# A change to a kernel

A Trainium2 kernel in raw Bass. Each change is traced through the code before it is run; then its result is given, and at the end why.

## The inputs

From the reference program:

~~~python
D_MODEL = 1024
BATCH = 1
SEQ = 256
DEPTH = 2
CHUNK = 64
GDN_HEADS = 8
GDN_DK = 128
GDN_DV = 128
GDN_CONV = 4
GDN_QK = GDN_HEADS * GDN_DK
GDN_V = GDN_HEADS * GDN_DV
GDN_IN = 2 * GDN_QK + 2 * GDN_V + 2 * GDN_HEADS
GDN_DT_MIN = 1e-3
GDN_DT_MAX = 1e-1
S5_GROUP = 16
S5_GROUPS = D_MODEL // S5_GROUP
S5_STATE = 64
S5_DT_MIN = 1e-3
S5_DT_MAX = 1e-1
D_FF = 11 * D_MODEL // 4
N_EXPERTS = 8
TOP_K = 2
D_FF_EXPERT = D_FF // 2
N_EVEN = (DEPTH + 1) // 2
N_ODD = DEPTH // 2
ALPHA = (2 * DEPTH) ** 0.25
BETA_INIT = (8 * DEPTH) ** -0.25
LN_EPS = 1e-5
NORM_EPS = 1e-6
DEPTH_2 = 1
PLE_DIM = 256
CONV_WIDTH = D_MODEL // 2
CONV_HEADS = 8
CONV_K = 3
SGU_WIDTH = D_MODEL // 2
SGU_HEADS = 8
SGU_HEAD_DIM = SGU_WIDTH // SGU_HEADS
CHUNK_2 = 128
MIX_WIDTH = CONV_WIDTH + SGU_WIDTH
IN_PROJ_WIDTH = 3 * CONV_WIDTH + 2 * SGU_WIDTH
N_GROUPS = 4
EXPERTS_PER_GROUP = 8
TOP_K_INNER = 2
D_EXPERT = D_MODEL // 2
EPS = 1e-6
_drawn_inputs = setup_inputs
def setup_inputs(seed=0):
    out = dict(first_inputs(seed))
    for name, value in second_inputs(seed + 1).items():
        if name != "x":
            out[name + "_2"] = value
    return out
def setup_inputs(seed=0):
    import zlib
    import numpy as np
    out = dict(_drawn_inputs(seed))
    spreads = {}
    factors = {'gdn_norm_g': 2.873,
     's5_lam_re': 8.0,
     's5_b_re': 3.083,
     's5_c_re': 3.142,
     'moe_b_router': 8.0,
     'g_sgu_2': 3.185,
     'b_group_2': 6.615,
     'b_router_2': 3.582,
     'g_ple_2': 7.891}
    for name, (base, spread) in spreads.items():
        noise = np.random.default_rng([zlib.crc32(name.encode()), seed]).standard_normal(out[name].shape)
        drawn = base * np.exp(spread * noise) if base else spread * noise
        out[name] = jnp.asarray(drawn.astype(out[name].dtype))
    for name, factor in factors.items():
        out[name] = (out[name] * factor).astype(out[name].dtype)
    return out
~~~

## The kernel

This version passes the check below. Parts that the changes do not touch are left out, as marked.

~~~python
from contextlib import ExitStack
from typing import NamedTuple
import numpy as np
import concourse.bass as bass
from concourse import mybir
F32 = mybir.dt.float32
F32R = mybir.dt.float32r
I32 = mybir.dt.int32
U32 = mybir.dt.uint32
ALU = mybir.AluOpType
ACT = mybir.ActivationFunctionType
AX = mybir.AxisListType
P = 128
SEQ, D = 256, 1024
HALVES, DC = SEQ // P, D // P
# ... lines 16 to 21 left out
PAIRS = S5_GROUPS // 2
STEP = 2
NSTEP = SEQ // STEP
FF_E = 1408
FF_BLOCKS = (4, 4, 3)
EXPERTS, SLOTS1 = 8, 128
# ... lines 28 to 34 left out
UNIT = 4096
# ... lines 36 to 45 left out
        self.sem, self.n = sem, 0
# ... lines 47 to 50 left out
def program(nc, I, out, upto="all"):
    ctx = ExitStack()
    with ctx:
# ... lines 54 to 56 left out
        def sem(name):
            if name not in sems:
                sems[name] = ctx.enter_context(nc.semaphore(name))
            return sems[name]
        xres = sb("xres", [P, HALVES, D])
        consts = sb("consts", [P, 2, P])
        ident, iota = consts[:, 0, :], consts[:, 1, :]
        front = sb("front", [P, UNIT])
        early = front[:, UNIT - 16 * P:].rearrange("p (i c) -> p i c", i=16)
        (cum, negm, blk, first64, last64, before, ones, upto_t, blk32, half_mask, lvl4, lvl5,
# ... lines 67 to 71 left out
        psum = ctx.enter_context(nc.psum_tensor("psum", [P, 8, 512], F32))
        bank = [psum[:, i, :] for i in range(8)]
# ... lines 74 to 107 left out
        s5_d = cs(DC)
        ln_cols = cs(2, DC)
        w_ln = cs(2, DC, EXPERTS)
        sums_ln = cs(2, EXPERTS)
        idx_u = sb("idx_u", [P, HALVES, 8], U32)
        w_r1, b_r1 = cs(DC, EXPERTS), cs(EXPERTS)
# ... lines 114 to 117 left out
        with nc.sbuf_tensor("sb_ring", [P, RING, UNIT], F32) as ring, \
                nc.sbuf_tensor("sb_xT", [P, DC, SEQ], F32) as xT, \
                nc.sbuf_tensor("sb_lnp", [P, 2, D], F32) as lnp, \
                nc.sbuf_tensor("sb_work", [P, WORK], F32) as work:
            pass
        ring_r = sb("ring_r", [P, RING, UNIT], F32R)
        xT_r = sb("xT_r", [P, DC, SEQ], F32R)
        lnp_r = sb("lnp_r", [P, 2, D], F32R)
        with nc.sbuf_tensor("sb_below_k0", [P, K0_AT], F32), \
                nc.sbuf_tensor("sb_k0_r", [P, D], F32R) as k0_r, \
                nc.sbuf_tensor("sb_below_ffn", [P, FFN_R_AT - K0_AT - D], F32), \
                nc.sbuf_tensor("sb_ffn_r", [P, 3 * D + 2 * SEQ], F32R) as ffn_r:
            pass
        with nc.sbuf_tensor("sb_below_gx", [P, GX_AT], F32), \
                nc.sbuf_tensor("sb_gx_r", [P, 4 * D], F32R) as gx_r, \
                nc.sbuf_tensor("sb_below_gw", [P, GW_AT - GX_AT - 4 * D], F32), \
                nc.sbuf_tensor("sb_gw_r", [P, 3, D], F32R) as gw_r:
# ... lines 135 to 162 left out
        with nc.sbuf_tensor("sb_spare", [P, UNIT], F32) as spare:
# ... lines 164 to 174 left out
        x1_high = xT_r.rearrange("p k t -> p (k t)").rearrange("p (h d) -> p h d", h=HALVES)
# ... lines 176 to 184 left out
        def phase_end(eng, n):
            eng.drain().then_inc(sem("phase_done"), 1)
            eng.wait_ge(sem("phase_done"), phase(n))
        def mm(o, lhsT, rhs, start=True, stop=True, **kw):
            return nc.tensor.matmul(o, lhsT, rhs, start=start, stop=stop, **kw)
        TSTAGE = {0: 0, 1: 1, 2: 2, 4: 3, 5: 4, 6: 5}
        D_S5IN, D_GLU, D_WIN2, D_WOUT2, D_PLE, D_END = 0, 8, 24, 44, 52, 60
        WOUT2_ORDER = ((0, 0), (0, 1), (1, 0), (1, 1), (0, 2), (0, 3), (1, 2), (1, 3))
        def dn_place(p):
            if p < D_GLU:
                return U_S5IN + p // 4, p % 4
            if p < D_WIN2:
                return U_GLU + (p - D_GLU) // 4, p % 4
# ... lines 198 to 203 left out
        def dn_columns(p):
            return p < D_GLU or D_WIN2 <= p < D_WIN2 + 12
        def dn_piece(tile, p):
            u, i = dn_place(p)
            if p < D_GLU:
# ... lines 209 to 211 left out
        def dn_buffer(p):
            t = s5_in_high if p < D_GLU else glu_high if p < D_WIN2 else mix_high if p < D_PLE else ple_high
            return t[:, p % 3, :].rearrange("p (k n) -> p k n", k=DC if dn_columns(p) else 2)
        def dn_high(act, p):
# ... lines 216 to 221 left out
            act.activation(dn_buffer(p), dn_piece(ring, p), ACT.Copy).then_inc(sem("dense_high"), 1)
        def dn_low(v, p):
            v.wait_ge(sem("dense_high"), p + 1)
            v.tensor_tensor(dn_piece(ring_r, p), dn_piece(ring, p), dn_buffer(p).bitcast(F32), ALU.subtract)\
             .then_inc(sem("dense_low"), 1)
# ... lines 227 to 295 left out
        def turn_half(pe, n, xn, h):
            for q in range(2):
                rows = max(m for m in ROWS_WRITTEN if m <= n)
                pe.wait_ge(sem("rows_normed"), rows_at(rows) + 2 * h + (q + 1 if rows < 4 else 2))
                for c in range(4):
                    ins = pe.transpose(turn_bank(n, h, q)[:, c * P:(c + 1) * P],
                                       xn[:, h, (4 * q + c) * P:(4 * q + c + 1) * P], ident)
                ins.then_inc(sem("turned"), 1)
        def turn_tensor(pe, n, xn):
            t = TSTAGE[n]
            for h in range(HALVES):
                if n > 0 or h > 0:
# ... lines 308 to 315 stand in the diff
                turn_half_evacuate(eng, n, gain, dst, h)
        def turn_half_evacuate(eng, n, gain, dst, h):
            t = TSTAGE[n]
            for q in range(2):
                eng.wait_ge(sem("turned"), 4 * t + 2 * h + q + 1)
                o = (xT if dst is None else dst)[:, 4 * q:4 * q + 4, h * P:(h + 1) * P]
                i = turn_bank(n, h, q)[:, :].rearrange("p (c t) -> p c t", c=4)
                if gain is None:
                    ins = eng.activation(o, i, ACT.Copy)
# ... lines 325 to 338 left out
        S = cw(HEADS, P)
# ... lines 340 to 373 left out
        def gd_high(act, s):
# ... lines 375 to 387 left out
            act.activation(gd_buffer(s), gd_piece(ring, s), ACT.Copy).then_inc(sem("gdn_high"), 1)
# ... lines 389 to 402 left out
        def head_sums(pe, e):
            pe.wait_ge(sem("sq_done"), e + 1)
            for h in range(HALVES):
                ins = mm(bank[7][:, 2 * HEADS * h + e:2 * HEADS * h + e + 1],
                         sq[e // HEADS][:, e % HEADS, h * P:(h + 1) * P], ones[:, 0:1])
            if e == 2 * HEADS - 1:
                ins.then_inc(sem("gates_ps"), 1)
        def awake(n, b):
            for _ in range(n):
                mm(bank[b][:, 0:P], ident, ident)
        def gdn_tensor(pe):
# ... lines 414 to 455 left out
            for G in range(NGRP):
# ... lines 457 to 461 left out
                for i in range(HD):
                    ins = pe.transpose(bank[4 + G % 2][:, i * P:(i + 1) * P], kT[:, h0 + i, h * P:(h + 1) * P], ident)
                ins.then_inc(sem("krows_ps"), 1)
                for i in range(HD):
                    ins = pe.transpose(bank[6 + G % 2][:, i * P:(i + 1) * P], vT[:, h0 + i, h * P:(h + 1) * P], ident)
                ins.then_inc(sem("vrows_ps"), 1)
            pe.wait_ge(sem("gates_vector"), 8)
            for G in range(NGRP):
# ... lines 470 to 477 left out
                for i in range(HD):
                    for r in CH:
                        mm(bank_own(3)[r, i, :], kbBo[:, HD * G + i, :], ident[:, r])
# ... lines 481 to 578 left out
            def turned_out(h):
                pe.wait_ge(sem("o_gated"), h + 1)
                for G in (2 * h, 2 * h + 1):
                    for i in range(HD):
                        ins = pe.transpose(bank[G][:, i * P:(i + 1) * P], o_rows[:, HD * G + i, :], ident)
# ... lines 584 to 598 left out
            awake(10, 4)
        def gdn_scalar(act):
            act.dma_start(conv_w, I["conv_w"]).then_inc(sem("first_loaded"), 16)
            act.wait_ge(sem("first_loaded"), 32)
            act.activation(gxh[:, :, :], xT[:, :, :], ACT.Copy).then_inc(sem("gdn_high"), 1)
# ... lines 604 to 638 left out
            for G in range(NGRP):
                act.wait_ge(sem("krows_ps"), G + 1)
                for i in range(HD):
                    h, e = G // 2, HD * (G % 2) + i
                    ins = act.activation(kd[:, HD * G + i, :], bank[4 + G % 2][:, i * P:(i + 1) * P], ACT.Copy,
                                         scale=kd_s[:, h, e:e + 1])
                ins.then_inc(sem("kd_done"), 1)
                act.wait_ge(sem("vrows_ps"), G + 1)
                for i in range(HD):
                    h, e = G // 2, HD * (G % 2) + i
                    ins = act.activation(vb[:, HD * G + i, :], bank[6 + G % 2][:, i * P:(i + 1) * P], ACT.Copy,
                                         scale=beta[:, h, e:e + 1])
# ... lines 651 to 654 left out
            for g in range(6 * NGRP):
# ... lines 656 to 658 left out
                act.activation(grp(Wo, g % NGRP), bank_own(g % 2), ACT.Copy).then_inc(sem("w_evac"), 1)
            for G in range(NGRP):
                act.wait_ge(sem("wt_ps"), G + 1)
                act.activation(grp(wT, G).rearrange("p i (c t) -> p c i t", c=2), wt_ps(G), ACT.Copy).then_inc(sem("wt_done"), 1)
# ... lines 663 to 682 left out
        def gdn_vector(v):
# ... lines 684 to 855 left out
            def x_low(h):
                for q in range(2):
                    o = (slice(None), slice(4 * q, 4 * q + 4), slice(h * P, (h + 1) * P))
                    v.wait_ge(sem("xT_ready"), 2 * h + q + 1)
                    v.tensor_tensor(xl[o], bank3(2 * h + q), xT_r[o].bitcast(F32), ALU.subtract).then_inc(sem("xl_ready"), 1)
# ... lines 861 to 885 left out
        k0 = fw(DC, P)
# ... lines 887 to 889 left out
        uT = fw(DC, SEQ)
        s5_hid = fw(DC, SEQ)
# ... lines 892 to 907 left out
        ff_silu = [s5_hid[:, 6 + i, :] for i in range(2)]
# ... lines 909 to 939 left out
        def ffn_tensor(pe):
            for s, (kind, b, c) in enumerate(FF_ORDER[:FF_LAST]):
# ... lines 942 to 955 left out
                else:
# ... lines 957 to 959 left out
                    for k in range(DC):
                        mm(o, wh_[:, k, :], xT_r[:, k, :], k == 0, False)
                        mm(o, wl_[:, k, :], xT_r[:, k, :], False, False)
# ... lines 963 to 979 left out
        def ffn_scalar(act):
            for s in range(FF_PIECES + 5):
                if s < FF_PIECES:
# ... lines 983 to 985 left out
                    act.activation(ff_buffer(s), ff_piece(ring, s), ACT.Copy).then_inc(sem("ffn_high"), 1)
# ... lines 987 to 993 left out
                if 0 <= s - 4 < FF_PIECES and FF_ORDER[s - 4][0] == "g":
# ... lines 995 to 999 left out
                    act.activation(ff_hh[:, f % 3, :], ff_silu[f % 2], ACT.Copy).then_inc(sem("ffn_hh"), 1)
# ... lines 1001 to 1006 left out
                if s == 8:
                    act.wait_ge(sem("s5_theta"), 1)
                    act.activation(sn, th, ACT.Sin).then_inc(sem("s5_polar"), 1)
                    act.activation(t0, th, ACT.Sin, scale=0.5).then_inc(sem("s5_polar"), 1)
# ... lines 1011 to 1014 left out
            turn_evacuate(act, 1, None, xT_r)
# ... lines 1016 to 1021 left out
        def ffn_vector(v):
# ... lines 1023 to 1038 left out
            for p in range(2):
                dn_low(v, D_S5IN + p)
# ... lines 1041 to 1047 left out
            for h in range(HALVES):
                for q in range(2):
                    o = (slice(None), slice(4 * q, 4 * q + 4), slice(h * P, (h + 1) * P))
                    v.wait_ge(sem("xT_ready"), 4 + 2 * h + q + 1)
                    v.tensor_tensor(s5_x_low[o], bank3(2 * h + q), xT_r[o].bitcast(F32), ALU.subtract)\
                     .then_inc(sem("xl_ready"), 1)
            dn_low(v, D_S5IN + 2)
# ... lines 1055 to 1060 left out
        def s5_prepare(v, s):
# ... lines 1062 to 1189 left out
                    turn(32, 16 * (i // 2), 16 * (i // 2) + 16, i % 2)
            if s == 49:
                square()
            for i in range(8):
                if s == (50, 52, 54, 56, 58, FF_PIECES + 5, FF_PIECES + 6, FF_PIECES + 7)[i]:
# ... lines 1195 to 1201 stand in the diff
        sums_T = work[:, SPLIT_AT:SPLIT_AT + DC * SEQ].rearrange("p (k t) -> p k t", k=DC)
        centred = work[:, XN_AT:XN_AT + 2 * D].rearrange("p (h d) -> p h d", h=HALVES)
        PQ = PAIRS // DC
        def s5_in():
            return psum[:, 2:2 + PQ, 0:2 * NSTEP].rearrange("p i (r t) -> p i r t", r=2)
        def own_step(pe):
            for q in range(DC):
                o = bank[6 + q // 4][:, (q % 4) * P:(q % 4 + 1) * P]
                def flat(t):
                    return t[:, PQ * q:PQ * (q + 1), :].rearrange("p a b -> p (a b)")
                mm(o, flat(bbar_r), flat(y0re), True, False)
# ... lines 1213 to 1219 stand in the diff
                dn_columns_tensor(pe, D_S5IN + c, bank[c % 2][:, 0:SEQ], xT_r, s5_x_low)
            def driven(q):
                pe.wait_ge(sem("s5_u_done"), q + 1)
                if q >= 1:
                    pe.wait_ge(sem("s5_pre"), q)
                for ri in range(2):
                    for s in range(STEP):
                        for i in range(PQ):
                            r = slice(32 * i, 32 * i + 32)
                            ins = mm(s5_in()[:, i, ri, :],
                                     bt[r, q, 2 * s + ri, :], uT[r, q, s::STEP], s == 0, s == STEP - 1)
                ins.then_inc(sem("s5_in_ps"), 1)
            def read_out(z):
# ... lines 1233 to 1241 stand in the diff
                    for i in range(PQ):
                        mm(yb[32 * i:32 * i + 32, :, 1], y0[:, PQ * z + i, :], hh[:, i, :], False, False, skip_group_check=True)
                    for i in range(PQ):
                        ins = mm(yb[32 * i:32 * i + 32, 1:, 0], y1[:, PQ * z + i, :], hh[:, i, 0:NSTEP - 1], False, True,
                                 skip_group_check=True)
                ins.then_inc(sem("s5_y_ps"), 1)
            projected(0)
            for q in range(3):
                projected(2 * q + 1)
# ... lines 1251 to 1265 stand in the diff
                    ins = pe.transpose(bank[2 * q + h][:, c * P:(c + 1) * P],
                                       xres[:, h, 512 * q + c * P:512 * q + (c + 1) * P], ident)
                ins.then_inc(sem("turned"), 1)
            def logits(h, q):
                pe.wait_ge(sem("xT_ready"), 4 * TSTAGE[2] + 2 * q + h + 1)
                for k in range(4 * q, 4 * q + 4):
                    ins = mm(bank[h][:, 0:EXPERTS], sums_T[:, k, h * P:(h + 1) * P], w_ln[:, 0, k, :], k == 0, k == DC - 1)
                if q == 1:
                    ins.then_inc(sem("logits_ps"), 1)
            def last_rows(h):
                t = slice(h * P, (h + 1) * P)
                for i in range(1, 4):
                    p = D_GLU + 12 + i
                    if h == 0:
                        pe.wait_ge(sem("dense_low"), p + 1)
                    wh_, wl_ = dn_buffer(p), dn_piece(ring_r, p)
                    for k in range(2):
                        kk = 2 * i + k
                        mm(bank[6 + h][:, :], xT_r[:, kk, t], wh_[:, k, :], False, False)
# ... lines 1285 to 1291 stand in the diff
                    dn_rows_tensor(pe, D_GLU + 4 * j + i, (bank[2 * j][:, :], bank[2 * j + 1][:, :]), xT_r, hid_low)
            last_rows(0)
            turned(0, 0)
            turned(1, 0)
            last_rows(1)
# ... lines 1297 to 1302 left out
            awake(6, 4)
        def s5_scalar(act):
            act.wait_ge(sem("xl_ready"), 8)
            load_norm(act, 2)
            for c in range(DC):
                if c + 3 < DC:
# ... lines 1309 to 1322 stand in the diff
                act.wait_ge(sem("dense_used"), D_GLU + (8, 14 + 2 * h)[j])
                if j > 0:
                    act.wait_ge(sem("glu_done"), h + 1)
                act.activation(glu_s[:, h, :], bank[4 * j + 2 + h][:, :], ACT.Sigmoid).then_inc(sem("glu_sig"), 1)
            def evacuated(h, q):
                act.wait_ge(sem("turned"), 4 * TSTAGE[2] + 2 * q + h + 1)
                act.activation(sums_T[:, 4 * q:4 * q + 4, h * P:(h + 1) * P], bank3(2 * q + h), ACT.Copy).then_inc(sem("xT_ready"), 1)
            for p in range(D_GLU + 8, D_GLU + 11):
# ... lines 1331 to 1333 left out
            for p in range(D_GLU + 11, D_WIN2):
# ... lines 1335 to 1345 left out
        def s5_vector(v):
            def turned_in(q):
                B = rotb[q % 2]
                v_re, v_im = s5_in()[:, :, 0, :], s5_in()[:, :, 1, :]
                cq, sq_ = cosT[:, PQ * q:PQ * (q + 1), :], sinT[:, PQ * q:PQ * (q + 1), :]
                v.wait_ge(sem("s5_in_ps"), q + 1)
                if q >= 2:
                    v.wait_ge(sem("s5_post"), q - 1)
# ... lines 1354 to 1360 stand in the diff
                v.tensor_tensor(B[:, 0], B[:, 0], B[:, 1], ALU.add)
                v.tensor_tensor(B[:, 2], B[:, 2], B[:, 3], ALU.subtract).then_inc(sem("s5_turned"), 1)
# ... lines 1363 to 1372 stand in the diff
                cq, sq_ = cosT[:, PQ * z:PQ * (z + 1), :], sinT[:, PQ * z:PQ * (z + 1), :]
                v.wait_ge(sem("s5_scan"), z + 1)
                if z >= 2:
                    v.wait_ge(sem("s5_y_ps"), z - 1)
                v.tensor_tensor(B[:, 4], B[:, 1], cq, ALU.mult)
                v.scalar_tensor_tensor(B[:, 5], B[:, 3], -1.0, sq_, ALU.mult, ALU.mult)
                v.tensor_tensor(B[:, 6], B[:, 1], sq_, ALU.mult)
                v.tensor_tensor(B[:, 7], B[:, 3], cq, ALU.mult).then_inc(sem("s5_post"), 1)
            dn_low(v, D_S5IN + 3)
            v.wait_ge(sem("router_loaded"), 80)
            for m in range(2):
                ins = v.tensor_tensor(w_ln[:, m, :, :], w_r1, bc(ln_cols[:, m, :], 2, EXPERTS), ALU.mult)
            ins.then_inc(sem("ln_scaled"), 1)
            for q in range(DC + 1):
                if q < DC:
                    turned_in(q)
# ... lines 1389 to 1398 stand in the diff
                    scanned(q - 1)
                if q == 2:
                    for i in range(2):
                        v.wait_ge(sem("k0_ps"), i + 1)
                        v.tensor_tensor(k0[:, 4 * i:4 * i + 4, :], bank[6 + i][:, :].rearrange("p (q c) -> p q c", q=4),
# ... lines 1404 to 1415 stand in the diff
            for p in range(D_GLU + 2, D_GLU + 11):
                dn_low(v, p)
            def summed(j, h):
                v.wait_ge(sem("glu_sig"), 2 * j + h + 1)
                v.tensor_tensor(glu_t, glu_s[:, h, :], bank[4 * j + h][:, :], ALU.mult).then_inc(sem("glu_done"), 1)
# ... lines 1421 to 1428 left out
            for h in range(HALVES):
                summed(0, h)
                moments(0, h)
                for p in ((D_GLU + 11, D_GLU + 12), (D_GLU + 13, D_GLU + 14, D_GLU + 15))[h]:
                    dn_low(v, p)
# ... lines 1434 to 1449 left out
                f = slice(512 * q, 512 * q + 512)
                v.scalar_tensor_tensor(xres[:, h, f], centred[:, h, f], rstd[:, h, :], lnp[:, 1, f], ALU.mult, ALU.add)\
                 .then_inc(sem("rows_normed"), 1)
        def hid_split(v, z):
# ... lines 1454 to 1465 stand in the diff
        sel = ew(HALVES, P)
        selg = ew(HALVES, P)
        selT = ew(SEQ)
        e_silu = [ew(512) for _ in range(2)]
# ... lines 1470 to 1485 left out
        mask1, comb1 = ew(HALVES, EXPERTS), ew(HALVES, EXPERTS)
        rank1 = ew(EXPERTS + 1, HALVES)
        gate1 = ew(EXPERTS + 1, HALVES)
# ... lines 1489 to 1492 left out
        def rank_tensor(pe, n, mask, ne):
            pe.wait_ge(sem("mask_ready"), 2 * n + 1)
            mm(bank[0][:, 0:ne], before, mask[:, 0, :])
            mm(bank[0][:, ne:2 * ne], ones, mask[:, 0, :], True, False)
            mm(bank[0][:, ne:2 * ne], before, mask[:, 1, :], False, True)
            mm(bank[1][:, 0:ne], ones, mask[:, 0, :], True, False)
            mm(bank[1][:, 0:ne], ones, mask[:, 1, :], False, True).then_inc(sem("rank_ps"), 1)
# ... lines 1500 to 1538 left out
        LAST_EXPERT = EXPERTS - 1
        def m1_pe_names(e):
# ... lines 1541 to 1543 left out
            if e == EXPERTS:
# ... lines 1545 to 1549 left out
        def m1_act_names(e):
# ... lines 1551 to 1553 left out
            if e == EXPERTS:
# ... lines 1555 to 1557 left out
        def m1_dve_names(e):
# ... lines 1559 to 1561 left out
            if e == EXPERTS:
# ... lines 1563 to 1566 left out
        def m1_counts(names_of):
            table, n = {}, 0
            for e in range(-1, EXPERTS + 1):
# ... lines 1570 to 1585 left out
        def split_high(act, e, i):
# ... lines 1587 to 1591 left out
            act.activation(wh[half_home(e, i)][:, 0:half_size(i)], half_raw(e, i), ACT.Copy).then_inc(sem("m1_high"), 1)
# ... lines 1593 to 1599 left out
        def moe1_tensor(pe):
            rank_tensor(pe, 0, mask1, EXPERTS)
# ... lines 1602 to 1610 left out
            def combine(last=False):
                for i in (0, 2, 1, 3) if last else range(4):
                    if last:
                        pe.wait_ge(dved, M1_DVE[EXPERTS, f"ol{i % 2}"])
# ... lines 1615 to 1636 left out
            def turn(e, b, o):
                pe.wait_ge(dved, M1_DVE[e, f"h{b}"])
                for c in range(FF_BLOCKS[b]):
                    ins = pe.transpose(o[:, c * P:(c + 1) * P], e_hid[:, c * P:(c + 1) * P], ident)
# ... lines 1641 to 1660 left out
            awake(16, 4)
# ... lines 1662 to 1665 left out
            for e in range(EXPERTS):
# ... lines 1667 to 1689 left out
                if even:
                    for o in range(2):
                        for h in range(HALVES):
                            ins = pe.transpose(bank[6][:, SEQ * o + P * h:SEQ * o + P * (h + 1)],
                                               sel_pair[:, h, P * o:P * (o + 1)].bitcast(F32), ident)
# ... lines 1695 to 1721 left out
        def moe1_scalar(act):
# ... lines 1723 to 1726 left out
            def gathered(e, i):
                act.wait_ge(ped, M1_PE[e, f"x{i}"])
                act.activation(xeh[:, 2 * i:2 * i + 2, :], pair_bank(i, e < 0).rearrange("p (k t) -> p k t", k=2), ACT.Copy)\
                   .then_inc(step, 1)
            def outputs(e):
                if e < EXPERTS:
                    act.wait_ge(ped, M1_PE[e - 1, "d2b"])
                for i in range(2):
                    if e == EXPERTS:
                        act.wait_ge(ped, M1_PE[LAST_EXPERT, ("d2a", "d2b")[i]])
                    act.activation(OUT_HIGH[(e - 1) % 2][:, 512 * i:512 * i + 512], bank[4 + i][:, :], ACT.Copy,
                                   scale=gate_slot[:, (e - 1) % 2:(e - 1) % 2 + 1]).then_inc(step, 1)
# ... lines 1739 to 1746 left out
            def turned(e, b):
                act.wait_ge(ped, M1_PE[e, f"t{b}"])
                act.activation(hth[:, b % 2, 0:FF_BLOCKS[b], :], bank3(6 if b == 0 else 7)[:, 0:FF_BLOCKS[b], :], ACT.Copy)\
                   .then_inc(step, 1)
            act.wait_ge(sem("logits_ps"), HALVES)
            for h in range(HALVES):
                act.wait_ge(sem("rows_normed"), rows_at(2) + 2 * h + 2)
                act.activation(x1_high[:, h, :], xres[:, h, :], ACT.Copy).then_inc(sem("rows_high"), 1)
# ... lines 1755 to 1759 left out
            for e in range(EXPERTS):
# ... lines 1761 to 1774 left out
                if even:
                    act.wait_ge(ped, M1_PE[e, "st"])
                    act.activation(selT_pair[:, :, :], bank[6][:, :].rearrange("p (o t) -> p o t", o=2), ACT.Copy).then_inc(step, 1)
                high(e, 16, 17)
                if even:
                    act.wait_ge(ped, M1_PE[e, "gs"])
                    act.activation(gate_slot, bank[2][:, 0:2], ACT.Copy).then_inc(step, 1)
# ... lines 1782 to 1801 left out
        def moe1_vector(v):
# ... lines 1803 to 1864 left out
            def weighted():
# ... lines 1866 to 1869 left out
                v.tensor_copy(gate1[:, 0:EXPERTS, :].rearrange("p e h -> p h e"), comb1[:, :, :]).then_inc(sem("mask_ready"), 1)
# ... lines 1871 to 1915 left out
            v.wait_ge(step, M1_DVE[EXPERTS, "c3"])
# ... lines 1917 to 2095 left out
        def moe2_scalar(act):
            act.wait_ge(sem("logits_ps"), 2 * HALVES)
            for h in range(HALVES):
                act.wait_ge(sem("rstd_ready"), 2 * 5 + h + 1)
                act.activation(x6_high[:, h, :], xres[:, h, :], ACT.Copy, scale=rstd[:, h, :]).then_inc(sem("rows_high"), 1)
# ... lines 2101 to 2107 left out
            def gathered(g, i):
                act.wait_ge(ped, M2_PE[g, f"x{i}"])
                for c in range(2):
                    q = 2 * i + c
                    ins = act.activation(xe_packs[q // 4][:, q % 4, :], packs_bank(i, g < 0)[:, 2 * P * c:2 * P * (c + 1)], ACT.Copy,
                                         scale=g_cols[:, 1, q:q + 1])
                ins.then_inc(step, 1)
            def outputs(g):
# ... lines 2116 to 2118 left out
                for i in range(2):
                    if g == PACKS:
                        act.wait_ge(ped, M2_PE[LAST_PACK, ("d1", "d3")[i]])
                    act.activation(out_even[:, 0, 512 * i:512 * i + 512], bank[4 + i][:, :], ACT.Copy,
                                   scale=gate_slot[:, (g - 1) % 2:(g - 1) % 2 + 1]).then_inc(step, 1)
# ... lines 2124 to 2128 left out
            for g in range(PACKS):
# ... lines 2130 to 2136 left out
                if even:
                    act.wait_ge(ped, M2_PE[g, "st"])
                    act.activation(selT_packs[:, :, :], bank[3][:, :].rearrange("p (o t) -> p o t", o=2), ACT.Copy).then_inc(step, 1)
                    act.wait_ge(ped, M2_PE[g, "gs"])
                    act.activation(gate_slot, bank[6][:, 0:2], ACT.Copy).then_inc(step, 1)
# ... lines 2142 to 2308 left out
        def overflow_scalar(act, n):
            nb = len(OVER_BLOCKS[n])
            step = sem(f"over_step{n}")
            with act.If(over_flag(act, n) == 1):
                with act.Fori(0, OVER_EXPERTS[n]) as it:
# ... lines 2314 to 2320 left out
                    act.activation(selT, bank[3][:, 0:SEQ], ACT.Copy).then_inc(step, 1)
# ... lines 2322 to 2382 left out
        def x2_round(act, n):
            t = TSTAGE[n]
            for h in range(HALVES):
                for q in range(2):
                    o = (slice(None), slice(4 * q, 4 * q + 4), slice(h * P, (h + 1) * P))
                    act.wait_ge(sem("xT_ready"), 4 * t + 2 * h + q + 1)
                    act.activation(xT_r[o], x2_whole[o], ACT.Copy).then_inc(sem("x_rounded"), 1)
        def x2_split(v, n, *halves):
            m = 0 if n == 4 else 1
            for h in halves or range(HALVES):
                for q in range(2):
                    o = (slice(None), slice(4 * q, 4 * q + 4), slice(h * P, (h + 1) * P))
                    v.wait_ge(sem("x_rounded"), 10 * m + 2 * h + q + 1)
                    v.tensor_tensor(x2_low[o], x2_whole[o], xT_r[o].bitcast(F32), ALU.subtract).then_inc(sem("x_split"), 1)
# ... lines 2397 to 2481 left out
        def mix2_scalar(act):
            mix2_loads(act)
            for c in range(NC2):
# ... lines 2485 to 2488 left out
                act.activation(cT[:, c, :], bank[c // 2][:, SEQ * (c % 2):SEQ * (c % 2) + SEQ], ACT.Copy).then_inc(sem("c_done"), 1)
            for p in range(D_WIN2 + 7, D_WIN2 + 17):
                dn_high(act, p)
            for c in range(NC2):
                act.wait_ge(sem("conv2_done"), c + 1)
                act.activation(y2_high[:, c, :], ycT[:, c, :], ACT.Copy).then_inc(sem("x_rounded"), 1)
            dn_high(act, D_WIN2 + 17)
            dn_high(act, D_WIN2 + 18)
            for j in range(2):
                for h in range(HALVES):
                    act.wait_ge(sem("dense_used"), D_WIN2 + 16 + 4 * j)
                    act.activation((ug, vg)[j][:, h, :], bank[6 + h if j == 0 else h][:, :], ACT.Gelu_apprx_tanh,
                                   scale=rstd[:, h, :]).then_inc(sem("gelu2_done"), 1)
# ... lines 2502 to 2509 left out
            for h in range(HALVES):
                act.wait_ge(sem("ys_ps"), h + 1)
                act.activation(y2_high[:, NC2:, h * P:(h + 1) * P], bank3(h), ACT.Copy).then_inc(sem("x_rounded"), 1)
# ... lines 2513 to 2515 left out
        def mix2_vector(v):
# ... lines 2517 to 2519 left out
            for h in range(HALVES):
                v.wait_ge(sem("rstd_ready"), 2 * 4 + h + 1)
                v.tensor_scalar(r_diag[:, h, :], ident, rstd[:, h, :], None, ALU.mult).then_inc(sem("mix2_operand"), 1)
# ... lines 2523 to 2525 left out
            for p in range(D_WIN2 + 4, D_WIN2 + 8):
                dn_low(v, p)
# ... lines 2528 to 2531 left out
            for c in range(NC2):
                dn_low(v, D_WIN2 + 8 + c)
# ... lines 2534 to 2540 left out
            for c in range(NC2):
                dn_low(v, D_WIN2 + 12 + c)
# ... lines 2543 to 2550 left out
            dn_low(v, D_WIN2 + 16)
# ... lines 2552 to 2554 left out
            for p in (D_WIN2 + 17, D_WIN2 + 18, D_WIN2 + 19, D_WOUT2, D_WOUT2 + 1):
                dn_low(v, p)
# ... lines 2557 to 2566 left out
            dn_low(v, D_WOUT2 + 2)
# ... lines 2568 to 2572 left out
            for p in range(D_WOUT2 + 3, D_WOUT2 + 6):
                dn_low(v, p)
# ... lines 2575 to 2578 left out
            for p in range(D_WOUT2 + 6, D_PLE):
                dn_low(v, p)
# ... lines 2581 to 2611 left out
        def emb_scalar(act, j, h):
            act.wait_ge(sem("side_ps"), 1 + 2 * j + h + 1)
            act.activation(emb[:, h, 512 * j:512 * j + 512], bank[4 + h][:, :], ACT.Copy).then_inc(sem("side_kept"), 1)
# ... lines 2615 to 2617 left out
        def sums_tensor(pe):
            for i in QUARTERS:
                pe.wait_ge(sem("m2_dve"), M2_DVE[PACKS, f"c{i}"])
                for c in range(4):
                    ins = pe.transpose(combine_bank(i)[:, c * P:(c + 1) * P],
                                       xres[:, i // 2, 512 * (i % 2) + c * P:512 * (i % 2) + (c + 1) * P], ident)
                ins.then_inc(sem("turned"), 1)
            awake(12, 0)
# ... lines 2626 to 2630 left out
        def sums_round(act):
            for m, i in enumerate(QUARTERS):
                act.wait_ge(sem("xT_ready"), 4 * TSTAGE[6] + m + 1)
                act.activation(quarter(xT_r, i), quarter(ple_whole, i), ACT.Copy).then_inc(sem("x_rounded"), 1)
        def sums_split(v):
            for m, i in enumerate(QUARTERS):
                v.wait_ge(sem("x_rounded"), 10 + m + 1)
                v.tensor_tensor(quarter(ple_low, i), quarter(ple_whole, i), quarter(xT_r, i).bitcast(F32), ALU.subtract)\
                 .then_inc(sem("x_split"), 1)
        def ple_tensor(pe):
            pe.wait_ge(sem("x_split"), 14)
            for j in range(2):
                for i in range(4):
                    dn_rows_tensor(pe, D_PLE + 4 * j + i, (bank[4 + 2 * j][:, :], bank[5 + 2 * j][:, :]), xT_r, ple_low)
        def ple_scalar(act):
# ... lines 2646 to 2650 left out
            for i in range(4):
# ... lines 2652 to 2654 left out
                act.activation(ple_g, bank[4 + i][:, :], ACT.Sigmoid, scale=rstd[:, i % 2, :]).then_inc(sem("ple_sig"), 1)
            norm_scalar(act, 7)
        def ple_vector(v):
            v.wait_ge(sem("dense_low"), D_PLE + 2)
            dn_low(v, D_PLE + 2)
            for h in range(HALVES):
                row_sums(v, 6, xres, h)
            for p in range(D_PLE + 3, D_END):
                dn_low(v, p)
# ... lines 2664 to 2678 left out
        def _(sp):
# ... lines 2680 to 2684 left out
            def released(u):
# ... lines 2686 to 2698 left out
                elif u < U_MOE1:
                    sp.wait_ge(sem("dense_used"), D_GLU + 4 * (u - U_GLU + 1))
# ... lines 2701 to 2715 left out
            for name, dst in (("w_ba", w_ba), ("a_log", a_log), ("dt_bias", dt_bias),
                              ("norm_g", norm_g), ("consts", consts[:, :, :]), ("early", early[:, :, :]), ("x_rows", xres[:, :, :]),
                              ("g_cols", g_cols), ("conv2_w", conv2_w), ("b_sp", b_sp), ("s5_d", s5_d)):
                sp.dma_start(dst, I[name]).then_inc(sem("small_loaded"), 16)
            load_norm(sp, 0)
            for name, dst in (("w_r1", w_r1), ("b_r1", b_r1), ("w_r2", w_r2), ("b_r2", b_r2), ("ln_cols", ln_cols)):
# ... lines 2722 to 2727 left out
            if LAST >= 2:
                for u in range(U_FFN, U_S5IN):
                    e, i = divmod(u - U_FFN, 9)
                    if u == U_FFN + RING:
                        sp.wait_ge(sem("phase_done"), phase(1))
# ... lines 2733 to 2752 left out
            if LAST >= 4:
# ... lines 2754 to 2762 left out
                for e in range(EXPERTS):
# ... lines 2764 to 2773 left out
            if LAST >= 5:
                dense_phase(U_WIN2, 5)
                dense_phase(U_WOUT2, 2)
                sp.wait_ge(sem("phase_done"), phase(4))
# ... lines 2778 to 2808 left out
                sp.dma_start(out[h], src[:, h, :]).then_inc(sem("stored"), 16)
            sp.wait_ge(sem("stored"), 16 * STORES)
        @block.tensor
        def _(pe):
# ... lines 2813 to 2818 stand in the diff
                awake(16, 4)
                turn_tensor(pe, 1, xres)
            if LAST >= 3:
                s5_tensor(pe)
            if LAST >= 4:
                moe1_tensor(pe)
                overflow_tensor(pe, 0)
                awake(24, 0)
# ... lines 2827 to 2829 left out
                awake(10, 0)
                phase_end(pe, 4)
            if LAST >= 5:
                mix2_tensor(pe)
            if LAST >= 6:
                moe2_tensor(pe)
                sums_tensor(pe)
            if LAST >= 7:
                ple_tensor(pe)
# ... lines 2839 to 2845 stand in the diff
                s5_scalar(act)
            if LAST >= 4:
                moe1_scalar(act)
                overflow_scalar(act, 0)
                for p in range(D_WIN2, D_WIN2 + 3):
# ... lines 2851 to 2853 left out
                phase_end(act, 4)
# ... lines 2855 to 2866 left out
        def _(v):
            gdn_vector(v)
            phase_end(v, 1)
# ... lines 2870 to 2873 left out
            if LAST >= 4:
# ... lines 2875 to 2882 left out
                phase_end(v, 4)
# ... lines 2884 to 2892 left out
        def _(g):
            gdn_gpsimd(g)
            phase_end(g, 1)
            if LAST >= 4:
                for p in range(D_WIN2, D_WIN2 + 3):
                    dn_low(g, p)
                x2_split(g, 4, 0)
                phase_end(g, 4)
            if LAST >= 6:
                for p in range(D_PLE, D_PLE + 2):
                    dn_low(g, p)
# ... lines 2904 to 2908 left out
    I = {name: nc.dram_tensor(name, a.shape, F32, kind="ExternalInput").ap() for name, a in arrays.items()}
# ... lines 2910 to 2913 left out
def constants():
# ... lines 2915 to 2923 left out
    half = np.zeros((P, P))
    half[:, 0] = (np.arange(P) // S5_CH) % 2 == 0
    half[:, 1] = (np.arange(P) // S5_CH) % 2 == 1
    early = [same & (k <= m), np.concatenate([own(np.where(k <= m, 0.0, NEG)), own(k == m)], axis=1), same,
             (k < CHUNK) & (m >= 0), (k >= CHUNK) & (m >= 0), k < m, (k >= 0) & (m >= 0), k <= m,
             k // 32 == m // 32, half] + levels[4:] + levels[:4]
    return [np.ascontiguousarray(np.stack([np.asarray(a, np.float32) for a in t], axis=1))
            for t in ([k == m, m + 0 * k], early)]
def layouts(inp):
# ... lines 2933 to 2954 left out
    A["s5_d"] = chunkcols(inp["s5_d"][0])
# ... lines 2956 to 2974 left out
    A["w_r1"], A["b_r1"] = kchunks(inp["moe_w_router"][0]), rep(inp["moe_b_router"][0])
# ... lines 2976 to 3006 left out
    exps = [blocks(inp["moe_w1"][0, e], inp["moe_w3"][0, e], inp["moe_w2"][0, e]) for e in range(EXPERTS)]
# ... lines 3008 to 3015 left out
~~~

## The check

Each version is built for the chip and then run in the instruction-level simulator with its race detector on. The run must end, and the outputs must be finite and agree with the reference within bounds. A version can fail by a data race, a semaphore race, a deadlock, NaN or inf, wrong values, a read of memory that it has not written, or a refusal by the build. The simulator fills memory that was never written with NaN and refuses most reads of bytes that still belong to an earlier tile.

## Change 1, to the kernel above

~~~diff
--- before.py
+++ after.py
@@ -308,8 +308,6 @@
                     turn_half(pe, n, xn, h)
             pe.wait_ge(sem("xT_ready"), 4 * (t + 1))
             if n in (0, 1):
-                if n == 0:
-                    awake(8, 4)
                 pe.wait_ge(sem("xl_ready"), 4 * (n + 1))
         def turn_evacuate(eng, n, gain, dst=None):
             for h in range(HALVES):
@@ -1195,7 +1193,7 @@
                     turn(64, 32 * (i // 2 % 2), 32 * (i // 2 % 2) + 32, i % 2, PAIRS // 2 * (i // 4), PAIRS // 2)
         ft = Carver(work, s5_tmp_at, WORK)
         rotb = [ft(8, PAIRS // DC, NSTEP) for _ in range(2)]
-        s5_y = [spare[:, 3 * D + SEQ * i:3 * D + SEQ * (i + 1)] for i in range(2)]
+        s5_ud = [spare[:, 3 * D + SEQ * i:3 * D + SEQ * (i + 1)] for i in range(2)]
         GLU_AT = 26112
         glu_s = work[:, GLU_AT:GLU_AT + D].rearrange("p (h n) -> p h n", h=HALVES)
         glu_t = work[:, GLU_AT + D:GLU_AT + D + 512]
@@ -1213,7 +1211,18 @@
                 ins = mm(o, flat(bbar_i), flat(y0im), False, True)
                 if q % 4 == 3:
                     ins.then_inc(sem("k0_ps"), 1)
+        ADDED = 3
+        def s5_sums():
+            return [bank[b][:, :].rearrange("p (i t) -> p i t", i=PQ) for b in range(2)]
         def s5_tensor(pe):
+            def added(q):
+                pe.wait_ge(sem("s5_pre"), q + 1)
+                pe.wait_ge(sem("s5_scan"), q)
+                for half in range(2):
+                    for k in range(2):
+                        ins = mm(bank[half][:, :], ident, rotb[q % 2][:, 2 * half + k, :, :].rearrange("p i t -> p (i t)"),
+                                 k == 0, k == 1)
+                ins.then_inc(sem("s5_turned"), 1)
             def projected(c):
                 if c >= 2:
                     pe.wait_ge(sem("s5_u_done"), c - 1)
@@ -1233,9 +1242,11 @@
                 if z == 0:
                     pe.wait_ge(sem("k0_done"), 2)
                 if z >= 2:
-                    pe.wait_ge(sem("s5_y_done"), z - 1)
+                    pe.wait_ge(sem("s5_gelu"), 2 * (z - 1))
+                pe.wait_ge(sem("s5_skip"), z + 1)
                 yb = bank[6 + z % 2][:, 0:SEQ].rearrange("p (n s) -> p n s", s=STEP)
-                mm(yb[:, :, 0], k0[:, z, :], uT[:, z, 0::STEP], True, False, skip_group_check=True)
+                mm(bank[6 + z % 2][:, 0:SEQ], ident, s5_ud[z % 2], True, False, skip_group_check=True)
+                mm(yb[:, :, 0], k0[:, z, :], uT[:, z, 0::STEP], False, False, skip_group_check=True)
                 pe.wait_ge(sem("s5_post"), z + 1)
                 for part, (y0, y1) in enumerate(((y0re, y1re), (y0re, y1re), (y0im, y1im), (y0im, y1im))):
                     hh = rotb[z % 2][:, 4 + part, :, :]
@@ -1251,15 +1262,20 @@
                 driven(q)
                 projected(2 * q + 2)
             projected(DC - 1)
-            for q in range(3, DC):
+            pe.wait_ge(sem("s5_u_done"), DC)
+            for q in range(ADDED, DC):
                 driven(q)
                 read_out(q - 3)
+                if q > ADDED:
+                    added(q - 1)
+            read_out(DC - 3)
+            added(DC - 1)
             pe.wait_ge(sem("ln_scaled"), 1)
             for m in range(2):
                 for k in range(DC):
-                    mm(bank[0][:, EXPERTS * m:EXPERTS * (m + 1)], ones, w_ln[:, m, k, :], k == 0, k == DC - 1)
-            for z in range(DC - 3, DC):
-                read_out(z)
+                    mm(bank[2][:, EXPERTS * m:EXPERTS * (m + 1)], ones, w_ln[:, m, k, :], k == 0, k == DC - 1)
+            read_out(DC - 2)
+            read_out(DC - 1)
             def turned(h, q):
                 pe.wait_ge(sem("glu_summed"), 2 * q + h + 1)
                 for c in range(4):
@@ -1285,7 +1301,7 @@
                         mm(bank[6 + h][:, :], hid_low[:, kk, t], wh_[:, k, :], False, False)
                         ins = mm(bank[6 + h][:, :], xT_r[:, kk, t], wl_[:, k, :], False, kk == DC - 1)
                 ins.then_inc(sem("dense_used"), 1 + h)
-            pe.wait_ge(sem("s5_y_done"), DC)
+            pe.wait_ge(sem("hid_split"), DC - 2)
             for j in range(4):
                 for i in range(4 if j < 3 else 1):
                     pe.wait_ge(sem("hid_split"), 2 * i + 2)
@@ -1309,14 +1325,21 @@
                     dn_high(act, D_S5IN + c + 3)
                 act.wait_ge(sem("dense_used"), D_S5IN + c + 1)
                 act.activation(uT[:, c, :], bank[c % 2][:, 0:SEQ], ACT.Copy).then_inc(sem("s5_u_done"), 1)
+            def skipped(z):
+                act.activation(s5_ud[z % 2], uT[:, z, :], ACT.Copy, scale=s5_d[:, z:z + 1]).then_inc(sem("s5_skip"), 1)
+            act.wait_ge(sem("s5_u_done"), DC)
+            skipped(0)
+            skipped(1)
             for q in range(DC):
                 if q == DC - 1:
                     act.wait_ge(sem("s5_in_ps"), DC)
                     for i in range(3):
                         dn_high(act, D_GLU + i)
-                act.wait_ge(sem("s5_y_done"), q + 1)
-                act.activation(xT_r[:, q, :], s5_y[q % 2], ACT.Gelu).then_inc(sem("s5_gelu"), 1)
-                act.activation(s5_hid[:, q, :], s5_y[q % 2], ACT.Gelu).then_inc(sem("s5_gelu"), 1)
+                act.wait_ge(sem("s5_y_ps"), q + 1)
+                act.activation(xT_r[:, q, :], bank[6 + q % 2][:, 0:SEQ], ACT.Gelu).then_inc(sem("s5_gelu"), 1)
+                act.activation(s5_hid[:, q, :], bank[6 + q % 2][:, 0:SEQ], ACT.Gelu).then_inc(sem("s5_gelu"), 1)
+                if q + 2 < DC:
+                    skipped(q + 2)
             for p in range(D_GLU + 3, D_GLU + 8):
                 dn_high(act, p)
             def gate(j, h):
@@ -1354,7 +1377,11 @@
                 v.tensor_tensor(B[:, 0], v_re, cq, ALU.mult)
                 v.tensor_tensor(B[:, 1], v_im, sq_, ALU.mult)
                 v.tensor_tensor(B[:, 2], v_im, cq, ALU.mult)
-                v.tensor_tensor(B[:, 3], v_re, sq_, ALU.mult).then_inc(sem("s5_pre"), 1)
+                if q < ADDED:
+                    ins = v.tensor_tensor(B[:, 3], v_re, sq_, ALU.mult)
+                else:
+                    ins = v.scalar_tensor_tensor(B[:, 3], v_re, -1.0, sq_, ALU.mult, ALU.mult)
+                ins.then_inc(sem("s5_pre"), 1)
             def summed(z):
                 B = rotb[z % 2]
                 v.wait_ge(sem("s5_pre"), z + 1)
@@ -1363,10 +1390,11 @@
             def scanned(z):
                 B = rotb[z % 2]
                 v.wait_ge(sem("s5_turned"), z + 1)
+                s_re, s_im = (B[:, 0], B[:, 2]) if z < ADDED else s5_sums()
                 for i in range(PQ):
                     dec = decay2[:, PQ * z + i:PQ * z + i + 1].to_broadcast([P, NSTEP])
-                    v.tensor_tensor_scan(B[:, 1, i, :], dec, B[:, 0, i, :], 0.0, ALU.mult, ALU.add)
-                    ins = v.tensor_tensor_scan(B[:, 3, i, :], dec, B[:, 2, i, :], 0.0, ALU.mult, ALU.add)
+                    v.tensor_tensor_scan(B[:, 1, i, :], dec, s_re[:, i, :], 0.0, ALU.mult, ALU.add)
+                    ins = v.tensor_tensor_scan(B[:, 3, i, :], dec, s_im[:, i, :], 0.0, ALU.mult, ALU.add)
                 ins.then_inc(sem("s5_scan"), 1)
             def turned_out(z):
                 B = rotb[z % 2]
@@ -1389,10 +1417,8 @@
                 for c in (2 * q + 4, 2 * q + 5):
                     if c < DC:
                         dn_low(v, D_S5IN + c)
-                if q >= 1:
+                if 1 <= q <= ADDED:
                     summed(q - 1)
-                if q >= 3:
-                    s5_out(v, q - 3)
                 if q >= 4:
                     hid_split(v, q - 4)
                 if q >= 1:
@@ -1404,12 +1430,11 @@
                                         bc(blk32, 1, 4), ALU.mult).then_inc(sem("k0_done"), 1)
                 if q >= 1:
                     turned_out(q - 1)
-            s5_out(v, DC - 2)
+            dn_low(v, D_GLU)
+            v.wait_ge(sem("s5_y_ps"), DC - 1)
+            v.tensor_scalar(sums_ln[:, 0, :], bank[2][:, 0:EXPERTS], -1.0, None, ALU.mult)
+            v.tensor_tensor(sums_ln[:, 1, :], bank[2][:, EXPERTS:2 * EXPERTS], b_r1, ALU.add)
             hid_split(v, DC - 3)
-            dn_low(v, D_GLU)
-            v.tensor_scalar(sums_ln[:, 0, :], bank[0][:, 0:EXPERTS], -1.0, None, ALU.mult)
-            v.tensor_tensor(sums_ln[:, 1, :], bank[0][:, EXPERTS:2 * EXPERTS], b_r1, ALU.add)
-            s5_out(v, DC - 1)
             hid_split(v, DC - 2)
             dn_low(v, D_GLU + 1)
             hid_split(v, DC - 1)
@@ -1454,12 +1479,6 @@
             v.wait_ge(sem("s5_gelu"), 2 * z + 2)
             v.tensor_tensor(hid_low[:, z, :], s5_hid[:, z, :], xT_r[:, z, :].bitcast(F32), ALU.subtract)\
              .then_inc(sem("hid_split"), 1)
-        def s5_out(v, z):
-            v.wait_ge(sem("s5_y_ps"), z + 1)
-            if z >= 2:
-                v.wait_ge(sem("s5_gelu"), 2 * (z - 1))
-            v.scalar_tensor_tensor(s5_y[z % 2], uT[:, z, :], s5_d[:, z:z + 1], bank[6 + z % 2][:, 0:SEQ], ALU.mult, ALU.add)\
-             .then_inc(sem("s5_y_done"), 1)
         ew = Carver(work, 0, WORK)
         xeT = ew(DC, P)
         assert ew.at == SEL_AT
@@ -2813,6 +2832,7 @@
             gdn_tensor(pe)
             turn_tensor(pe, 0, xres)
             phase_end(pe, 1)
+            awake(8, 4)
             if LAST >= 2:
                 ffn_tensor(pe)
                 own_step(pe)
@@ -2839,7 +2859,7 @@
         @block.scalar
         def _(act):
             gdn_scalar(act)
-            phase_end(act, 1)
+            act.drain().then_inc(sem("phase_done"), 1)
             if LAST >= 2:
                 ffn_scalar(act)
             if LAST >= 3:
~~~

### Trace

1. Hunks in order.
- H1: `awake(8, 4)` (bank 4) leaves `turn_tensor`.
- H2: `s5_y` becomes `s5_ud`, same bytes of `spare`.
- H3: new `ADDED = 3`, `s5_sums()` (banks 0, 1) and PE `added(q)`: waits `s5_pre`, `s5_scan`; reads `rotb[q % 2][:, 0..3]`; increments `s5_turned`.
- H4: `read_out` waits `s5_gelu`, `s5_skip`; a new identity matmul of `s5_ud` opens bank 6 + z % 2; the k0 matmul has start False.
- H5: PE order changes; wait `s5_u_done >= 8`; `w_ln` sums move to bank 2.
- H6: `s5_y_done >= 8` becomes `hid_split >= 6`.
- H7: ACT `skipped(z)` writes `s5_ud`; the Gelus read banks 6/7 after `s5_y_ps`.
- H8: `B[:, 3]` is negated for q >= 3.
- H9: scans read banks 0/1 for z >= 3.
- H10: `summed` only for z = 0..2; `s5_out` calls go.
- H11: DVE tail; `sums_ln` reads bank 2 after `s5_y_ps >= 7`.
- H12: `s5_out` is deleted.
- H13: `awake(8, 4)` follows `phase_end(pe, 1)`.
- H14: ACT drains and increments `phase_done` without waiting.

2. PE order: driven(3), read_out(0), driven(4), read_out(1), added(3), driven(5), read_out(2), added(4), driven(6), read_out(3), added(5), driven(7), read_out(4), added(6), read_out(5), added(7), sums, read_out(6), read_out(7). DVE trip q: turned_in(q), summed(q-1) for q <= 3, hid_split(q-4), scanned(q-1), turned_out(q-1).

3. A cycle? Trip 4: turned_in(4) needs driven(4) (`s5_pre >= 4`, trip 3). hid_split(0) needs Gelu(0), so read_out(0), so `s5_post >= 1` (trip 1). scanned(3) needs added(3), behind read_out(1) (`s5_post >= 2`), with `s5_pre >= 4` and `s5_scan >= 3` from trip 3. Trip 7: scanned(6) needs added(6), behind read_out(4), which needs `s5_post >= 5` (trip 5) and `s5_gelu >= 6`. Trip 8: hid_split(4) needs read_out(4); scanned(7) needs added(7), behind read_out(5) (`s5_post >= 6`, trip 6). `dn_high(D_GLU + i)` before Gelu(7) has waits left out. No printed cycle.

4. `s5_turned` now has two incrementers. DVE gives 1..3. added(3) waits `s5_scan >= 3`, which follows scanned(2)'s wait on 3. added(q) likewise follows scanned(q-1)'s wait on q. Each value has one source.

5. Banks 0/1: the last projected copy is covered by `s5_u_done >= 8`. added(q+1) waits `s5_scan >= q+1`, the end of scanned(q)'s reads. Each half holds 4·128 = 512 fp32, one bank. Values: B0 + B1 and B2 + (−v_re·sin) equal the old sums. The scan takes one PSUM input, which is legal.

6. `rotb` rewrites: scanned(q) overwrites `B[:, 1]`, `B[:, 3]` after `s5_turned >= q+1`. turned_in(q+2) follows scanned(q) on DVE and waits `s5_post >= q+1`. Ordered after added(q)'s reads.

7. `s5_ud`: skipped(z+2) follows ACT's wait `s5_y_ps >= z+1`, which sits on read_out(z)'s last matmul. The Trainium skill, "TensorE: Matmul & The Clock Gate", states matmuls end in program order, so the identity matmul has finished reading. PE reads after `s5_skip >= z+1`. skipped(0) reads `uT` after ACT's own wait on `s5_u_done >= 8`.

8. Banks 6/7: the identity matmul with start True writes all 256 columns on 128 partitions, so later matmuls add. z >= 2 waits `s5_gelu >= 2(z-1)`, both Gelus of z-2. z = 0, 1 follow `k0_done >= 2`.

9. Bank 2 sums: `s5_in` spans banks 2..5. The sums follow added(7), which waited `s5_pre >= 8`, carried by turned_in(7)'s last read. DVE reads after `s5_y_ps >= 7`, raised by read_out(6), issued after the sums. Closed for the write.

10. The tail now calls hid_split(5), (6), (7), while the loop covers z = 0..4 (q = 4..8). Total 8. `hid_split >= 6` means hid_split(5) is done. It comes after the two `sums_ln` reads in DVE program order, and after scanned(7). This is the purpose of H6: GLU writes to banks 0/1 (j = 0) and 2/3 (j = 1, which also follows `hid_split >= 8`) come later. The increment is attached to a later DVE instruction, not to the readers; the Trainium skill, "PSUM — Partial Sum Buffer", calls the VectorE queue strict FIFO, which gives in-order execution but is the only link.

11. H6 drops a wait that covered banks 6/7. GLU j = 3 writes banks 6/7 after `hid_split >= 8` (j = 0, i = 3), which follows `s5_gelu >= 16`. Closed. GLU reads of `xT_r` chunk pairs wait `hid_split >= 2i+2`, after the Gelus.

12. Removed with `s5_out`: DVE's waits `s5_y_ps >= z+1` and `s5_gelu`. turned_out(z) keeps `s5_y_ps >= z-1` for `B[:, 4..7]`. Later DVE writes into `work` (`glu_t`, `hid_low`) follow hid_split waits on `s5_gelu`, which imply `s5_y_ps`. Gelu(q) overwrites `xT_r[:, q]` after read_out(q), past all projected matmuls. `s5_hid[:, 6..7]` aliases `ff_silu`, long finished by `xl_ready >= 8`. Does `hid_low` alias `uT` or `s5_x_low`? Its definition is left out; hid_split(z) follows Gelu(z), and later `uT` chunks are read by PE as before.

13. H7: the dn_high calls at q = 7 follow the wait `s5_in_ps >= 8`, as before; the buffer `glu_high` is defined in lines left out.

14. H13: `awake` writes bank 4 after PE waits the whole phase 1, so no phase-1 reader remains. It raises no semaphore. Later readers of bank 4 wait on later PE matmuls.

15. H14: ACT enters `ffn_scalar` without waiting for PE, DVE or GpSimd to finish phase 1. Its first write is `act.activation(ff_buffer(s), ff_piece(ring, s), ACT.Copy)`. PE's `turn_tensor(pe, 0)` ends by waiting `xT_ready >= 4` and `xl_ready >= 4`; DVE's `x_low` reads banks and `xT_r` and writes `xl` at that time. `ffn_r` is laid over `work` from `FFN_R_AT`, near `gx_r`/`gw_r`. At ACT's end of phase, the GDN matmuls are done, since ACT evacuated the turn that follows them. The remaining foreign accesses are `xl`, `xT_r`, PSUM. Whether `ff_buffer(0..)` overlaps `xl` or a GpSimd buffer, and the waits in lines 983 to 985, are left out.

16. `phase_done` itself: ACT still adds 1, so `phase(1)` is reached only with all increments. ACT's next increment is `phase_end(act, 4)`, after ACT waited on PE and DVE work that follows their phase-1 waits. SP's wait on `phase(1)` precedes loads that the FFN needs. No early fill.

17. At s = 8 the Sin writes wait `s5_theta`, raised by DVE after its `phase_end`. Ordered.

18. Weighing: no printed line shows a certain fault. The possible ones are the dropped phase wait on ACT (step 15, layout unseen) and the bank-2 reads closed only by a later DVE increment (step 10). The riskiest new visible access is added(q) writing banks 0/1 against the scans, closed by `pe.wait_ge(sem("s5_scan"), q)` and `s5_u_done >= DC`. The forecast is a pass, with a data race as the likeliest alternative.

Verdict before the run: it passes the check (chance of passing: 62 in 100).

### Result

The version passed the check.

## Why change 1 passed

A near version failed with a data race:

~~~text
PsumBankConflict: PSUM bank conflict (core 0): Activation READ(psum) and the earlier PE WRITE(psum) both use PSUM bank 6, partitions 0-31, and nothing orders them: the earlier instruction is PE instruction #3497 and engine Activation is only synchronized with PE instructions through #3488.
Prior Instruction I-4690 :  PE Matmult out=[dt.float32@psum_set+3328:[[4096, 128], [1, 8]]] in=[dt.float32@sb_front_set+732:[[4096, 128], [1, 8]], dt.float32@sb_front_set+2816:[[4096, 128], [1, 128]]] start_tensor_calc=False stop_tensor_calc=False tile_size=(128, 128) tile_position=(0, 0) 
[cut]
~~~

From that version to this one:

~~~diff
--- before.py
+++ after.py
@@ -1269,10 +1269,10 @@
                 if q > ADDED:
                     added(q - 1)
+            read_out(DC - 3)
+            added(DC - 1)
             pe.wait_ge(sem("ln_scaled"), 1)
             for m in range(2):
                 for k in range(DC):
-                    mm(bank[6][:, SEQ + EXPERTS * m:SEQ + EXPERTS * (m + 1)], ones, w_ln[:, m, k, :], k == 0, k == DC - 1)
-            read_out(DC - 3)
-            added(DC - 1)
+                    mm(bank[2][:, EXPERTS * m:EXPERTS * (m + 1)], ones, w_ln[:, m, k, :], k == 0, k == DC - 1)
             read_out(DC - 2)
             read_out(DC - 1)
@@ -1432,7 +1432,7 @@
                     turned_out(q - 1)
             dn_low(v, D_GLU)
-            v.wait_ge(sem("s5_y_ps"), DC - 2)
-            v.tensor_scalar(sums_ln[:, 0, :], bank[6][:, SEQ:SEQ + EXPERTS], -1.0, None, ALU.mult)
-            v.tensor_tensor(sums_ln[:, 1, :], bank[6][:, SEQ + EXPERTS:SEQ + 2 * EXPERTS], b_r1, ALU.add)
+            v.wait_ge(sem("s5_y_ps"), DC - 1)
+            v.tensor_scalar(sums_ln[:, 0, :], bank[2][:, 0:EXPERTS], -1.0, None, ALU.mult)
+            v.tensor_tensor(sums_ln[:, 1, :], bank[2][:, EXPERTS:2 * EXPERTS], b_r1, ALU.add)
             hid_split(v, DC - 3)
             hid_split(v, DC - 2)
~~~

The weak place was the bank for the `w_ln` sums. The rule is in the message and in the Trainium skill, "PSUM — Partial Sum Buffer": two engines must be ordered per bank and quadrant, even on disjoint columns.

The near version wrote `bank[6][:, SEQ + EXPERTS * m:...]` straight after `added(6)`. The offset 3328 in I-4690 is 6·512 + 256 with 8 columns, which is the m = 0 sum. ACT's Gelus for q = 4 read `bank[6][:, 0:SEQ]` after `s5_y_ps >= 5`, which covers PE only through `read_out(4)`. The sums have no wait on `s5_gelu`. That Gelu is likely the reader, and #3488 likely ends `read_out(4)`. By the skill page, an overlap on a chip raises `PSUM_COLLISION` (not run).

This version writes `bank[2]` after `added(DC - 1)`. Its `pe.wait_ge(sem("s5_pre"), q + 1)` is 8, raised by the last read of `s5_in()` (banks 2 to 5) in `turned_in(7)`. The printed ACT code next reads bank 2 in `gate`, behind `dense_used`. DVE reads the sums after `v.wait_ge(sem("s5_y_ps"), DC - 1)`; the value 7 comes from `read_out(6)`, issued after them. In `s5_tensor`'s scan loop only `read_out` now writes bank 6, behind `s5_gelu >= 2 * (z - 1)` for z >= 2.

The trace in hindsight. Step 9 decided it, though it did not list ACT's readers of bank 2, and step 18 ranked `added(q)` as riskier.

Step 10's "is the only link" is false for banks 0/1: `read_out(7)` waits `s5_post >= 8`, raised by `turned_out(7)` after its wait `s5_scan >= 8`. The words hold for the two `sums_ln` reads of bank 2.

Steps 12, 13, 15 and 17 rested on left-out lines: the place of `hid_low`, the waits in `dn_high`, the layout of `ff_buffer`, and the source of `s5_theta`.

The pass settles, for the simulator, the dropped phase wait on ACT and the bank-2 reads closed by a later DVE increment. On a chip both are not run.

To carry over. When a change moves a small matmul output into spare columns of a PSUM bank, list every engine that reads or writes that bank around that point, whatever the columns. Check that a semaphore orders each of them with the new matmuls, both before and after.
